# Retention and pooling mixer followed by a routed expert layer

A Trainium2 kernel in raw Bass, and a series of changes to it. Each change is traced through the code, then its result is given.

The mixer walks 32 row tiles of 128 rows, after a setup that handles the meta rows as tile -1, and the router, experts and combine stages follow it. The sync engine loads weight chunks, tables and rows; the scalar and vector engines split each weight chunk into a high and a low part, so that the tensor engine can form products in three passes. Within a tile the tensor engine projects, transposes and multiplies into eight PSUM banks, while the scalar, vector and gpsimd engines copy out, rotate, mask, normalise and subtract. The order is made by hand with counting semaphores: table loads count on `params0`, `params1` and `params`, finished weight splits on `w_lo`, and most other steps count one per tile.

## The inputs

The reference program's inputs, by name, type and shape:

~~~text
x: float32 [1, 4096, 1024]
meta_tokens: float32 [16, 1024]
ln_emb_g: float32 [1024]
ln_emb_b: float32 [1024]
w_in: float32 [1, 1024, 2048]
pool_w: float32 [1, 4, 128, 128]
pool_b: float32 [1, 4, 128]
pool_scale: float32 [1, 512]
w_out: float32 [1, 1024, 1024]
ln1_g: float32 [1, 1024]
ln1_b: float32 [1, 1024]
router_group_w: float32 [1, 1024, 4]
router_group_b: float32 [1, 4]
router_expert_w: float32 [1, 1024, 32]
router_expert_b: float32 [1, 32]
expert_w_gate: float32 [1, 32, 1024, 512]
expert_w_up: float32 [1, 32, 1024, 512]
expert_w_down: float32 [1, 32, 512, 1024]
ln2_g: float32 [1, 1024]
ln2_b: float32 [1, 1024]
~~~

## The kernel

This version passes the check below. Parts that the changes do not touch are left out, as marked.

~~~python
from contextlib import ExitStack
import numpy as np
import concourse.bass as bass
from concourse import mybir
ALU = mybir.AluOpType
ACT = mybir.ActivationFunctionType
AX = mybir.AxisListType
F32 = mybir.dt.float32
BF16 = mybir.dt.bfloat16
F16 = mybir.dt.float16
I32 = mybir.dt.int32
U32 = mybir.dt.uint32
P = 128
D = 1024
KT = D // P
SEQ = 4096
TILES = SEQ // P
N_META = 16
HEADS = 4
DK = 64
DV = 128
HALF = DK // 2
QK = 2 * HEADS * DK
RET = HEADS * DV
POOL_WINDOWS = (2, 4, 8, 16)
GROUPS_P = len(POOL_WINDOWS)
POOL = GROUPS_P * P
IN_COLS = QK + 2 * RET + POOL
BANK = 512
N_GROUPS = 4
PER_GROUP = 8
EXPERTS = N_GROUPS * PER_GROUP
LOGITS = N_GROUPS + EXPERTS
D_E = 512
HT = D_E // P
TOP = 2
BLOCKS = SEQ * TOP // P + EXPERTS
RUN_BLOCKS = BLOCKS + 1
TABLE = RUN_BLOCKS + 2
SLOT = 2 * KT * D_E + HT * D
PART = SLOT // 3
LN_EPS = 1e-5
GN_EPS = 1e-6
ALPHA = 2 ** 0.25
W_SCALE = 256.0
def shape_constants():
# ... lines 47 to 49 left out
    angle = (np.maximum(pos, 0)[:, :, None] * inv).astype(np.float64)
    cos = np.cos(angle).astype(np.float32).transpose(1, 0, 2)
    sin = np.sin(angle).astype(np.float32).transpose(1, 0, 2)
    log_g = np.log1p(-np.power(2.0, -5.0 - np.arange(HEADS)))
    decay = np.concatenate([np.exp((row[:, None] + 1) * log_g), np.exp(-(row[:, None] + 1) * log_g) * DK ** -0.5], 1)
    chunk = np.exp(P * log_g)
    chunk_decay = np.stack([np.repeat(chunk[2 * p:2 * p + 2], DK) for p in range(HEADS // 2)], 1)
    j, i = row[:, None], row[None, :]
    causal = (j <= i).astype(np.float32)
    band = np.stack([((i - j >= 0) & (i - j < w)) / w - (i == j) for w in POOL_WINDOWS], 1)
    band_prev = np.stack([(i - j + P < w) / w for w in POOL_WINDOWS], 1)
    return {
        "cos": np.ascontiguousarray(cos / W_SCALE, np.float32), "sin": np.ascontiguousarray(sin / W_SCALE, np.float32),
        "decay": decay.astype(np.float32), "chunk_decay": chunk_decay.astype(np.float32),
        "causal": causal, "band": band.astype(np.float32), "band_prev": band_prev.astype(np.float32),
        "ident": np.eye(P, dtype=np.float32), "meta_rows": (row >= P - N_META).astype(np.float32)[:, None],
        "before": (j < i).astype(np.float32),
# ... lines 67 to 83 left out
def run_tiles(eng, first, last, loop_from, loop_to, body):
    for t in range(first, loop_from):
        body(Tile(0, t))
    pairs = (loop_to - loop_from + 1) // 2
    with eng.Fori(0, pairs) as i:
        body(Tile(i, loop_from))
        body(Tile(i, loop_from + 1))
    for t in range(loop_to + 1, last + 1):
        body(Tile(0, t))
def wait_past(eng, sem, value):
    if not (isinstance(value, int) and value <= 0):
        eng.wait_ge(sem, value)
class Chain:
# ... lines 97 to 104 left out
class Memory:
    def __init__(self, nc, ctx):
        self.nc, self.ctx = nc, ctx
    def sb(self, name, shape, dt):
        return self.ctx.enter_context(self.nc.sbuf_tensor(name, shape, dt))
    def ps(self, name, shape, dt):
        return self.ctx.enter_context(self.nc.psum_tensor(name, shape, dt))
    def sem(self, name):
        return self.ctx.enter_context(self.nc.semaphore(name))
def mixer(nc, a, keep):
    ctx = ExitStack()
    with ctx:
# ... lines 117 to 125 left out
        CHUNKS = KT + KT // 2
# ... lines 127 to 130 left out
        ln1_g, ln1_b = m.sb("ln1_g", [P, D], F32), m.sb("ln1_b", [P, D], F32)
        cos, sin = m.sb("cos_sb", [P, TILES + 1, HALF], F32), m.sb("sin_sb", [P, TILES + 1, HALF], F32)
        decay = m.sb("decay_sb", [P, 2 * HEADS], F32)
        chunk_decay = m.sb("chunk_decay_sb", [P, 2], F32)
        causal = m.sb("causal_sb", [P, P], F32)
        band, band_prev = m.sb("band_sb", [P, GROUPS_P, P], F32), m.sb("band_prev_sb", [P, GROUPS_P, P], F32)
        ident = m.sb("ident_sb", [P, P], F32)
# ... lines 138 to 156 left out
        pooled_t = m.sb("pooled_t", [P, POOL], F32)
        pool_out = m.sb("pool_out", [P, POOL], F32)
        h1_t = m.sb("h1_t", [P, D], F32)
        stats = m.sb("stats", [P, 2, 2, 6], F32)
        moments = m.sb("moments", [P, 2, 2], F32)
        rstd = m.sb("rstd", [P, 2, 2], F32)
        g_stats = m.sb("g_stats", [P, HEADS, 6], F32)
        g_moments = m.sb("g_moments", [P, HEADS, 2], F32)
        g_rstd = m.sb("g_rstd", [P, 2, HEADS], F32)
        minus_half = m.sb("minus_half", [P, HEADS], F32)
        eps = m.sb("eps", [P, 3, HEADS], F32)
        bank = m.ps("bank", [P, 8, BANK], F32)
        QK_B, V_B, U_B, GATE_B, OUT_B, TR_B, TR2_B = 0, 1, 2, 3, 4, 6, 7
        weights_loaded = [m.sem(f"weights_loaded{s}") for s in range(len(chunk_at))]
        w_hi, w_lo = m.sem("w_hi"), m.sem("w_lo")
        params = m.sem("params")
        ready = m.sem("constants_ready")
        x_loaded = [m.sem(f"x_loaded{s}") for s in range(2)]
        stored = [m.sem(f"h1_stored{s}") for s in range(2)]
        names = ("stats0 rstd0 hdone htr hthi htlo qkdone vdone udone gatedone rotdone qkscaled vcopied ucopied "
                 "silu qktr qkt_copied bandmm band_copied scoremm masked poolmm pool_fin pool_hi pool_lo kvmm retmm "
                 "state_new gstats grstd ret_fin ret_tr ret_hi ret_lo outmm residual based stats1 rstd1 h1done h1hi h1lo h1tr "
                 "h1t_copied routermm logits_done").split()
        s = {n: m.sem(n) for n in names}
        dve_chain, pool_chain, passed = m.sem("dve_chain"), m.sem("pool_chain"), m.sem("passed")
        params0, params1 = m.sem("params0"), m.sem("params1")
        FIRST, LOOP_FROM, LOOP_TO = 0, 3, TILES - 2
        block = ctx.enter_context(nc.Block())
        @block.sync
        def _(sp):
            def param(dst, src, sem=params):
                sp.dma_start(dst, src).then_inc(sem, 16)
            def load_x(t, rows=None):
                if not (isinstance(t.i, int) and t.n < 1):
                    sp.wait_ge(s["hdone"], t.n)
                src = a["x"][bass.ds(t.n * P, P), :]
                sp.dma_start(x_in[:, t.slot, :], src).then_inc(x_loaded[t.slot], 16)
            w_in_v = a["w_in"].rearrange("(k p) n -> k p n", p=P)
            w_out_v = a["w_out"].rearrange("(k two p) n -> k p two n", p=P, two=2)
            def load_chunk(k):
                buffer, uses = chunk_buffer(k)
                if uses > 1:
                    sp.wait_ge(w_lo, 1 + max(j for j in range(k) if chunk_buffer(j)[0] == buffer))
                dst = chunk_at[buffer]
                if k < KT:
                    sp.dma_start(dst, w_in_v[k]).then_inc(weights_loaded[buffer], 16)
                else:
                    sp.dma_start(dst.rearrange("p (two n) -> p two n", two=2),
                                 w_out_v[k - KT]).then_inc(weights_loaded[buffer], 16)
            load_chunk(0)
            sp.wait_ge(ready, 1)
            sp.dma_start(x_in[P - N_META:P, 1, :], a["meta"]).then_inc(x_loaded[1], 16)
            param(ln0_g[:], a["ln0_g"].partition_broadcast(P), params0)
            param(ln0_b[:], a["ln0_b"].partition_broadcast(P), params0)
            param(ident[:], a["ident"], params0)
            param(meta_rows[:], a["meta_rows"], params0)
            load_chunk(1)
            load_x(Tile(0, 0))
            for k in range(2, KT):
                load_chunk(k)
            for dst, name in ((cos, "cos"), (sin, "sin"), (decay, "decay"), (chunk_decay, "chunk_decay")):
                param(dst[:], a[name], params1)
            for dst, name in ((causal, "causal"),
                              (band, "band"), (band_prev, "band_prev"), (pool_b, "pool_b"),
                              (pool_scale, "pool_scale")):
                param(dst[:], a[name])
            load_chunk(KT)
            load_chunk(KT + 1)
            param(pool_w[:], a["pool_w"].rearrange("g c d -> c g d"))
            param(ln1_g[:], a["ln1_g"].partition_broadcast(P))
            param(ln1_b[:], a["ln1_b"].partition_broadcast(P))
            param(router_w[:, :, 0:N_GROUPS], a["rg_w"].rearrange("(k p) n -> p k n", p=P))
            param(router_w[:, :, N_GROUPS:], a["re_w"].rearrange("(k p) n -> p k n", p=P))
            param(router_b[:, 0:N_GROUPS], a["rg_b"].partition_broadcast(P))
            param(router_b[:, N_GROUPS:], a["re_b"].partition_broadcast(P))
            load_x(Tile(0, 1))
            load_chunk(KT + 2)
            load_chunk(KT + 3)
            load_x(Tile(0, 2))
            def body(t):
                static = isinstance(t.i, int)
                if not static or t.n + 3 < TILES:
                    load_x(t + 3)
                if not static or t.n >= 1:
                    p = t - 1
                    rows = bass.ds(p.n * P, P)
                    sp.wait_ge(s["h1done"], p.n + 1)
                    sp.dma_start(keep["h1_dram"][rows, :], h1[:, p.slot, :]).then_inc(stored[p.slot], 16)
                    sp.wait_ge(s["h1hi"], p.n + 1)
                    sp.wait_ge(s["h1lo"], p.n + 1)
                    sp.dma_start(keep["parts_dram"][rows, :],
                                 stage[:, p.slot, D:2 * D].bitcast(BF16)).then_inc(stored[p.slot], 16)
            for t in range(0, 1):
                body(Tile(0, t))
            with sp.Fori(0, (TILES - 4) // 2) as i:
                body(Tile(i, 1))
                body(Tile(i, 2))
            for t in range(TILES - 3, TILES + 1):
                body(Tile(0, t))
            for slot in range(2):
                sp.wait_ge(stored[slot], TILES // 2 * 32)
        @block.gpsimd
        def _(pool):
# ... lines 260 to 270 left out
            def ln_rstd(which, count):
                pool.wait_ge(s[f"stats{which}"], count)
                inverse_root(rstd[:, which, 0:1], rstd[:, which, 1:2], moments[:, which, 1:2],
                             eps[:, which, 0:1], 1).then_inc(s[f"rstd{which}"], 1)
            def scale_qk(t, count):
                pool.wait_ge(s["rotdone"], count)
                nc.gpsimd.tensor_tensor(qk[:].rearrange("p (h d) -> p h d", d=DK),
                                        rot_a[:].rearrange("p (h d) -> p h d", d=DK),
                                        decay[:].unsqueeze(2).to_broadcast([P, 2 * HEADS, DK]),
                                        ALU.mult).then_inc(s["qkscaled"], 1)
            def body(t):
                static = isinstance(t.i, int)
                if not static or t.n < TILES:
                    if not static or t.n >= 0:
                        scale_qk(t, t.n + 2)
                    if not static or t.n + 1 < TILES:
                        ln_rstd(0, t.n + 3)
                if not static or t.n >= 1:
                    p = t - 1
                    ln_rstd(1, p.n + 1)
                if not static or t.n < TILES:
                    pool.wait_ge(s["gstats"], t.n + 1)
                    inverse_root(g_rstd[:, 0, :], g_rstd[:, 1, :], g_moments[:, :, 1], eps[:, 2, :],
                                 HEADS).then_inc(s["grstd"], 1)
                if not static or t.n >= 1:
                    pool.wait_ge(s["h1done"], p.n + 1)
                    pool.wait_ge(s["h1hi"], p.n + 1)
                    nc.gpsimd.tensor_tensor(h1_parts[1][:, p.slot, :], h1[:, p.slot, :], h1_parts[0][:, p.slot, :],
                                            ALU.subtract).then_inc(s["h1lo"], 1)
            ln_rstd(0, 1)
            ln_rstd(0, 2)
            pool.wait_ge(params1, 16 * 4)
            scale_qk(Tile(0, -1), 1)
            for t in range(LOOP_FROM):
                body(Tile(0, t))
            base, STEPS = chain.steps, 3
            with pool.Fori(0, (LOOP_TO - LOOP_FROM + 1) // 2) as i:
                for k in range(2):
                    chain.base, chain.steps = base + i * (2 * STEPS) + STEPS * k, 0
                    body(Tile(i, LOOP_FROM + k))
                    assert chain.steps == STEPS
            chain.base, chain.steps = base + (LOOP_TO - LOOP_FROM + 1) * STEPS, 0
            for t in range(LOOP_TO + 1, TILES + 1):
                body(Tile(0, t))
        @block.scalar
        def _(act):
            def split_weights(ks):
                for k in ks:
                    buffer, uses = chunk_buffer(k)
                    act.wait_ge(weights_loaded[buffer], 16 * uses)
                    if k == KT:
                        act.wait_ge(w_lo, len(chunk_at))
                    if k < KT:
                        dst = w_in[0][:, k, :]
                    else:
                        dst = w_out[0][:, 2 * (k - KT):2 * (k - KT) + 2, :].rearrange("p two n -> p (two n)")
                    nc.scalar.activation(dst, chunk_at[buffer], ACT.Copy, scale=W_SCALE).then_inc(w_hi, 1)
# ... lines 328 to 330 left out
            def h_high(t):
                copy_out(h_t[0][:], bank[:, TR_B:TR_B + 2, :].rearrange("p b n -> p (b n)"), "htr", t.n + 2, "hthi")
            def body(t):
                static = isinstance(t.i, int)
                main = not static or t.n < TILES
                p, pp = t - 1, t - 2
                if main:
                    act.wait_ge(s["kvmm"], t.n + 1)
                    if not static or t.n > 0:
                        act.wait_ge(s["retmm"], t.n)
                    copy_out(v[:], bank[:, V_B, :], "vdone", t.n + 2, "vcopied", 1 / W_SCALE)
                if not static or 1 <= t.n <= TILES:
                    if not static or t.n > 1:
                        act.wait_ge(s["outmm"], p.n)
                    copy_out(mix_t[0][:, 0:RET], bank[:, TR_B, :], "ret_tr", p.n + 1, "ret_hi")
                if not static or t.n >= 2:
                    if not static or t.n > 2:
                        act.wait_ge(s["routermm"], pp.n)
                    copy_out(h1_t[:], bank[:, OUT_B:OUT_B + 2, :].rearrange("p b n -> p (b n)"), "h1tr", pp.n + 1,
                             "h1t_copied")
                if main:
                    if not static or t.n >= 2:
                        act.wait_ge(stored[t.slot], 32 * t.half)
                    act.wait_ge(s["hdone"], t.n + 2)
                    nc.scalar.activation(h1[:, t.slot, :], h[:, t.slot, :], ACT.Copy,
                                         scale=ALPHA * W_SCALE).then_inc(s["based"], 1)
                    if not static or t.n > 0:
                        act.wait_ge(s["bandmm"], t.n)
                    copy_out(u[:, t.slot, :], bank[:, U_B, :], "udone", t.n + 2, "ucopied", 1 / W_SCALE)
                    act.wait_ge(s["gatedone"], t.n + 1)
                    if not static or t.n > 0:
                        act.wait_ge(s["ret_fin"], t.n)
                    nc.scalar.activation(gate[:], bank[:, GATE_B, :], ACT.Silu, scale=1 / W_SCALE).then_inc(s["silu"], 1)
                    if not static or t.n + 1 < TILES:
                        h_high(t + 1)
                    act.wait_ge(s["qktr"], t.n + 1)
                    pairs = bank[:, TR_B, :].rearrange("p (j n) -> p j n", j=4)
                    nc.scalar.activation(k_t[:], pairs[:, 2:4, :], ACT.Copy).then_inc(s["qkt_copied"], 1)
                    nc.scalar.activation(q_t[0:DK, 0, :, :], pairs[0:DK, 0:2, :], ACT.Copy).then_inc(s["qkt_copied"], 1)
                    nc.scalar.activation(q_t[DK:P, 1, :, :], pairs[DK:P, 0:2, :], ACT.Copy).then_inc(s["qkt_copied"], 1)
                    copy_out(pooled_t[:], bank[:, TR2_B, :], "bandmm", t.n + 1, "band_copied")
                    copy_out(mix_t[0][:, RET:], pool_out[:], "pool_fin", t.n + 1, "pool_hi")
                if not static or 1 <= t.n <= TILES:
                    act.wait_ge(s["h1done"], p.n + 1)
                    nc.scalar.activation(h1_parts[0][:, p.slot, :], h1[:, p.slot, :], ACT.Copy).then_inc(s["h1hi"], 1)
            split_weights(range(2))
            h_high(Tile(0, -1))
            split_weights(range(2, KT))
            copy_out(v[:], bank[:, V_B, :], "vdone", 1, "vcopied", 1 / W_SCALE)
            copy_out(u[:, 1, :], bank[:, U_B, :], "udone", 1, "ucopied", 1 / W_SCALE)
            h_high(Tile(0, 0))
            split_weights(range(KT, CHUNKS))
            act.wait_ge(ready, 3)
            act.wait_ge(w_lo, CHUNKS)
            run_tiles(act, FIRST, TILES + 1, LOOP_FROM, LOOP_TO, body)
        @block.vector
        def _(dve):
            chain = Chain(dve, dve_chain)
            def low(dst, full, high, wait, count, done):
                dve.wait_ge(s[wait], count)
                nc.vector.tensor_tensor(dst, full, high, ALU.subtract).then_inc(s[done], 1)
            def split_weights(ks):
                for k in ks:
                    if k < KT:
                        hi, lo = (w_in[q][:, k, :] for q in range(2))
                    else:
                        j = 2 * (k - KT)
                        hi, lo = (w_out[q][:, j:j + 2, :].rearrange("p two n -> p (two n)") for q in range(2))
                    buffer, uses = chunk_buffer(k)
                    dve.wait_ge(weights_loaded[buffer], 16 * uses)
                    dve.wait_ge(w_hi, k + 1)
                    nc.vector.scalar_tensor_tensor(out=lo, in0=chunk_at[buffer], scalar=W_SCALE, in1=hi,
                                                   op0=ALU.mult, op1=ALU.subtract).then_inc(w_lo, 1)
            def ln_stats(which, src):
                nc.vector.bn_stats(stats[:, which, 0, :], src[:, 0:BANK])
                chain.link(nc.vector.bn_stats(stats[:, which, 1, :], src[:, BANK:D]), passed)
                return nc.vector.bn_aggr(moments[:, which, :], stats[:, which, :, :])
            def ln_apply(which, dst, src, g, b):
                chain.link(nc.vector.scalar_tensor_tensor(out=dst, in0=src, scalar=moments[:, which, 0:1], in1=g,
# ... lines 410 to 412 left out
            def ln0_stats(t):
                dve.wait_ge(x_loaded[t.slot], 16 * ((t + 1).half + 1))
                ln_stats(0, x_in[:, t.slot, :]).then_inc(s["stats0"], 1)
            def ln0_apply(t):
                if not (isinstance(t.i, int) and t.n < 1):
                    dve.wait_ge(s["htr"], t.n)
                    if not (isinstance(t.i, int) and t.n < 2):
                        dve.wait_ge(s["based"], t.n - 1)
                dve.wait_ge(s["rstd0"], t.n + 2)
                ins = ln_apply(0, h[:, t.slot, :], x_in[:, t.slot, :], ln0_g[:], ln0_b[:])
                return ins
            def rotate(t):
                dve.wait_ge(s["qkdone"], t.n + 2)
                if not (isinstance(t.i, int) and t.n < 0):
                    dve.wait_ge(s["qkscaled"], t.n + 1)
                x = bank[:, QK_B, :].rearrange("p (h s f) -> p h s f", s=2, f=HALF)
                o = rot_a[:].rearrange("p (h s f) -> p h s f", s=2, f=HALF)
                o2 = rot_b[:].rearrange("p (h s f) -> p h s f", s=2, f=HALF)
                c = cos[:, bass.ds(t.n + 1, 1), :].to_broadcast([P, 2 * HEADS, HALF])
                sn = sin[:, bass.ds(t.n + 1, 1), :].to_broadcast([P, 2 * HEADS, HALF])
                nc.vector.tensor_tensor(o[:, :, 0, :], x[:, :, 0, :], c, ALU.mult)
                nc.vector.tensor_tensor(o[:, :, 1, :], x[:, :, 1, :], c, ALU.mult)
# ... lines 435 to 438 left out
            def h_low(t):
                low(h_t[1][:], bank[:, TR_B:TR_B + 2, :].rearrange("p b n -> p (b n)"), h_t[0][:], "hthi",
                    t.n + 2, "htlo")
            def new_state(t):
                dve.wait_ge(s["kvmm"], t.n + 2)
                if not (isinstance(t.i, int) and t.n < 0):
                    dve.wait_ge(s["retmm"], t.n + 1)
                chain.link(nc.vector.tensor_tensor(state[:], state[:],
                                                   bank[:, GATE_B, 0:2 * DV].rearrange("p (j n) -> p j n", j=2), ALU.add))
                nc.vector.tensor_tensor(state[:], state[:], chunk_decay[:].unsqueeze(2).to_broadcast([P, 2, DV]),
                                        ALU.mult).then_inc(s["state_new"], 1)
            def body(t):
# ... lines 451 to 472 left out
                if main:
                    dve.wait_ge(s["scoremm"], t.n + 1)
                    nc.vector.tensor_tensor(scores[:], bank[:, QK_B, :].rearrange("p (h n) -> p h n", h=HEADS),
                                            causal[:].unsqueeze(1).to_broadcast([P, HEADS, P]),
                                            ALU.mult).then_inc(s["masked"], 1)
                    dve.wait_ge(s["poolmm"], t.n + 1)
# ... lines 479 to 497 left out
                    dve.wait_ge(s["rstd1"], p.n + 1)
                    ln_apply(1, h1[:, p.slot, :], h1[:, p.slot, :], ln1_g[:], ln1_b[:]).then_inc(s["h1done"], 1)
                if main:
                    low(mix_t[1][:, RET:], pool_out[:], mix_t[0][:, RET:], "pool_hi", t.n + 1, "pool_lo")
                    dve.wait_ge(s["grstd"], t.n + 1)
                    if not static or t.n > 0:
                        dve.wait_ge(s["ret_tr"], t.n)
                    for hd in range(HEADS):
                        cols = slice(hd * DV, (hd + 1) * DV)
                        ins = nc.vector.tensor_scalar(ret[:, cols], bank[:, U_B, cols], g_moments[:, hd, 0:1],
                                                      g_rstd[:, 0, hd:hd + 1], ALU.subtract, ALU.mult)
                    chain.link(ins)
                    dve.wait_ge(s["silu"], t.n + 1)
                    nc.vector.tensor_tensor(ret[:], ret[:], gate[:], ALU.mult).then_inc(s["ret_fin"], 1)
            dve.wait_ge(ready, 3)
            dve.wait_ge(params0, 16 * 4)
            ln0_stats(Tile(0, -1))
            chain.link(ln0_apply(Tile(0, -1)))
            nc.vector.tensor_scalar(h[:, 1, :], h[:, 1, :], meta_rows[:, 0:1], None, ALU.mult).then_inc(s["hdone"], 1)
            split_weights(range(2))
            h_low(Tile(0, -1))
            split_weights(range(2, 4))
            ln0_stats(Tile(0, 0))
            ln0_apply(Tile(0, 0)).then_inc(s["hdone"], 1)
            split_weights(range(4, KT))
            dve.wait_ge(params1, 16 * 4)
            rotate(Tile(0, -1))
            new_state(Tile(0, -1))
            h_low(Tile(0, 0))
            split_weights(range(KT, CHUNKS))
            dve.wait_ge(params, 16 * 12)
            for t in range(LOOP_FROM):
                body(Tile(0, t))
            base, STEPS = chain.steps, 9
            with dve.Fori(0, (LOOP_TO - LOOP_FROM + 1) // 2) as i:
                for k in range(2):
                    chain.base, chain.steps = base + i * (2 * STEPS) + STEPS * k, 0
                    body(Tile(i, LOOP_FROM + k))
                    assert chain.steps == STEPS, chain.steps
            chain.base, chain.steps = base + (LOOP_TO - LOOP_FROM + 1) * STEPS, 0
            for t in range(LOOP_TO + 1, TILES + 2):
                body(Tile(0, t))
        @block.tensor
        def _(pe):
            def three_passes(dst, lhs, rhs, kts, done):
                last = kts - 1
                for k in range(kts):
                    nc.tensor.matmul(dst, lhs(0, k), rhs(0, k), start=k == 0, stop=False)
                    nc.tensor.matmul(dst, lhs(0, k), rhs(1, k), start=False, stop=False)
                for k in range(kts):
                    ins = nc.tensor.matmul(dst, lhs(1, k), rhs(0, k), start=False, stop=k == last)
                if done is not None:
                    ins.then_inc(s[done], 1)
            def transpose_h(t):
                pe.wait_ge(s["hdone"], t.n + 2)
                if not (isinstance(t.i, int) and t.n < 0):
                    pe.wait_ge(s["htlo"], t.n + 1)
                if not (isinstance(t.i, int) and t.n < 2):
                    pe.wait_ge(s["ret_lo"], t.n - 1)
                    if not (isinstance(t.i, int) and t.n < 3):
                        pe.wait_ge(s["logits_done"], t.n - 2)
                for k in range(KT):
                    ins = nc.tensor.transpose(bank[:, TR_B + k // 4, (k % 4) * P:(k % 4 + 1) * P],
                                              h[:, t.slot, k * P:(k + 1) * P], ident[:])
                ins.then_inc(s["htr"], 1)
# ... lines 563 to 565 left out
            def kv_products(t):
                pe.wait_ge(s["qkscaled"], t.n + 2)
                pe.wait_ge(s["vcopied"], t.n + 2)
                for hd in range(HEADS):
                    r, j = hd % 2, hd // 2
                    ins = nc.tensor.matmul(bank[r * DK:(r + 1) * DK, GATE_B, j * DV:(j + 1) * DV],
                                           qk[:, (HEADS + hd) * DK:(HEADS + hd + 1) * DK],
                                           v[:, hd * DV:(hd + 1) * DV], start=True, stop=True)
                ins.then_inc(s["kvmm"], 1)
            def body(t):
# ... lines 576 to 590 left out
                    ins.then_inc(s["ret_tr"], 1)
                if not static or t.n >= 2:
                    pe.wait_ge(s["h1done"], pp.n + 1)
                    for k in range(KT):
                        ins = nc.tensor.transpose(bank[:, OUT_B + k // 4, (k % 4) * P:(k % 4 + 1) * P],
                                                  h1[:, pp.slot, k * P:(k + 1) * P], ident[:])
                    ins.then_inc(s["h1tr"], 1)
                if main:
                    if static and t.n == 0:
                        pe.wait_ge(s["ucopied"], 1)
                    project(U_B, QK + 2 * RET, "udone")
                if not static or t.n >= 2:
                    pe.wait_ge(s["h1t_copied"], pp.n + 1)
                    for k in range(KT):
                        ins = nc.tensor.matmul(bank[:, TR2_B, 0:LOGITS], h1_t[:, k * P:(k + 1) * P], router_w[:, k, :],
                                               start=k == 0, stop=k == KT - 1)
                    ins.then_inc(s["routermm"], 1)
                if main:
                    pe.wait_ge(s["state_new"], t.n + 1)
                    project(GATE_B, QK + RET, "gatedone")
                    if not static or t.n + 1 < TILES:
                        transpose_h(t + 1)
                if not static or 1 <= t.n <= TILES:
                    pe.wait_ge(s["ret_lo"], p.n + 1)
                    pe.wait_ge(s["pool_lo"], p.n + 1)
                    if static and t.n == 1:
                        pe.wait_ge(w_lo, CHUNKS)
                    for half in range(2):
                        three_passes(bank[:, OUT_B + half, :], lambda q, k: mix_t[q][:, k * P:(k + 1) * P],
                                     lambda q, k: w_out[q][:, k, half * BANK:(half + 1) * BANK], KT,
                                     "outmm" if half else None)
                if main:
                    pe.wait_ge(s["qkscaled"], t.n + 2)
                    if not static or t.n + 1 < TILES:
                        pe.wait_ge(s["htlo"], t.n + 3)
                    else:
                        pe.wait_ge(s["logits_done"], pp.n + 1)
                    for j in range(4):
                        ins = nc.tensor.transpose(bank[:, TR_B, j * P:(j + 1) * P], qk[:, j * P:(j + 1) * P], ident[:])
                    ins.then_inc(s["qktr"], 1)
                    pe.wait_ge(s["ucopied"], t.n + 2)
                    for g in range(GROUPS_P):
                        cols = slice(g * P, (g + 1) * P)
                        nc.tensor.matmul(bank[:, TR2_B, cols], u[:, t.slot, cols], band[:, g, :], start=True, stop=False)
                        ins = nc.tensor.matmul(bank[:, TR2_B, cols], u[:, p.slot, cols], band_prev[:, g, :],
                                               start=False, stop=True)
                    ins.then_inc(s["bandmm"], 1)
                    pe.wait_ge(s["qkt_copied"], 3 * t.n + 3)
                    pe.wait_ge(s["rotdone"], t.n + 2)
                    for hd in range(HEADS):
                        ins = nc.tensor.matmul(bank[:, QK_B, hd * P:(hd + 1) * P], k_t[:, hd // 2, :],
                                               q_t[:, hd % 2, hd // 2, :], start=True, stop=True)
# ... lines 643 to 647 left out
                        cols = slice(g * P, (g + 1) * P)
                        ins = nc.tensor.matmul(bank[:, V_B, cols], pool_w[:, g, :], pooled_t[:, cols],
                                               start=True, stop=True)
                    ins.then_inc(s["poolmm"], 1)
                    pe.wait_ge(s["masked"], t.n + 1)
                    for hd in range(HEADS):
                        cols = slice(hd * DV, (hd + 1) * DV)
                        nc.tensor.matmul(bank[:, U_B, cols], scores[:, hd, :], v[:, cols], start=True, stop=False)
                        ins = nc.tensor.matmul(bank[:, U_B, cols], q_t[:, hd % 2, hd // 2, :],
                                               state[:, hd // 2, :], start=False, stop=True)
                    ins.then_inc(s["retmm"], 1)
            pe.wait_ge(params0, 16 * 4)
            transpose_h(Tile(0, -1))
            pe.wait_ge(s["htlo"], 1)
            for k in range(KT):
                pe.wait_ge(w_lo, k + 1)
                for b, col, done in ((QK_B, 0, "qkdone"), (V_B, QK, "vdone"), (U_B, QK + 2 * RET, "udone")):
                    for q_h, q_w in ((0, 0), (0, 1), (1, 0)):
                        ins = nc.tensor.matmul(bank[:, b, :], h_t[q_h][:, k * P:(k + 1) * P],
                                               w_in[q_w][:, k, col:col + BANK], start=k == 0 and q_h + q_w == 0,
                                               stop=k == KT - 1 and q_h == 1)
                    if k == KT - 1:
                        ins.then_inc(s[done], 1)
            transpose_h(Tile(0, 0))
            kv_products(Tile(0, -1))
            pe.wait_ge(params, 16 * 12)
            run_tiles(pe, FIRST, TILES + 1, LOOP_FROM, LOOP_TO, body)
def weight_slots(nc, ctx):
    m = Memory(nc, ctx)
    raw = m.sb("raw", [P, 2 * SLOT], F32)
    return {
        "raw": raw, "hi": raw[:].bitcast(BF16),
        "lo": m.sb("w_low", [P, 2 * SLOT], BF16),
        "ident": [m.sb(f"ident_{q}", [P, P], dt) for q, dt in enumerate((BF16, F16))],
        "loaded": [[m.sem(f"w_loaded{i}{j}") for j in range(3)] for i in range(2)],
        "low": m.sem("w_low_made"),
    }
def load_expert(eng, a, w, e, free=None):
    sources = (("w_gate", D_E), ("w_up", D_E), ("w_down", D))
    for part, (name, width) in enumerate(sources):
        at = e.slot * SLOT + part * PART
        if free is not None:
            eng.wait_ge(free[0][part], free[1])
        src = a[name].rearrange("e (k p) n -> e p k n", p=P)[bass.ds(e.n, 1), :, :, :].squeeze(0)
        eng.dma_start(w["raw"][:, at:at + PART].rearrange("p (k n) -> p k n", n=width),
                      src).then_inc(w["loaded"][e.slot][part], 16)
def low_parts(eng, engine, w, slot, count):
    for part in range(3):
        at = slot * SLOT + part * PART
        eng.wait_ge(w["loaded"][slot][part], 16 * count)
        engine.tensor_tensor(w["lo"][:, at:at + PART], w["raw"][:, at:at + PART],
                             w["hi"][:, 2 * at + 1:2 * (at + PART):2], ALU.subtract).then_inc(w["low"], 1)
def router(nc, a, keep, w):
    ctx = ExitStack()
    with ctx:
        m = Memory(nc, ctx)
        T, G, J, E = TILES, N_GROUPS, PER_GROUP, EXPERTS
# ... lines 705 to 738 left out
        HOT = 6
# ... lines 740 to 752 left out
        BIG = 1e9
# ... lines 754 to 777 left out
        def _(dve):
            chain = Chain(dve, step)
            L = chain.link
# ... lines 781 to 901 left out
def experts(nc, a, keep, w):
    ctx = ExitStack()
    with ctx:
        m = Memory(nc, ctx)
        w_lo, w_hi, ident = w["lo"], w["hi"], w["ident"]
        xg = m.sb("xg", [P, 2, 2 * D], BF16)
        x_t = [m.sb(f"x_t{q}", [P, 2, D], dt) for q, dt in enumerate((BF16, F16))]
# ... lines 909 to 916 left out
        GATE_B, UP_B, Y_B = 0, 1, 2
# ... lines 918 to 947 left out
        def _(dve):
            low_parts(dve, nc.vector, w, 1, 1)
            with dve.Fori(1, EXPERTS // 2) as i:
                for slot in range(2):
                    low_parts(dve, nc.vector, w, slot, i + 1)
# ... lines 953 to 962 left out
            def body(b):
                gather(b + 2)
                pool.wait_ge(s["silu"], b.n + 1)
                pool.wait_ge(s["upcopied"], b.n + 1)
                wait_past(pool, s["hidlo"], b.n)
                nc.gpsimd.tensor_tensor(hid[:], silu_g[:], up[:], ALU.mult).then_inc(s["hid"], 1)
                pool.wait_ge(s["hidhi"], b.n + 1)
                nc.gpsimd.tensor_tensor(hid_parts[1][:], hid[:], hid_parts[0][:], ALU.subtract).then_inc(s["hidlo"], 1)
# ... lines 971 to 1000 left out
            def body(b, before=True):
                copy_x(b + 1)
                act.wait_ge(s["gate"], b.n + 1)
                wait_past(act, s["hid"], b.n)
                nc.scalar.activation(silu_g[:], bank[:, GATE_B, :], ACT.Silu).then_inc(s["silu"], 1)
                if before:
                    hid_out(b - 1)
                copy_out(up[:], bank[:, UP_B, :], "up", b.n + 1, "upcopied")
                act.wait_ge(s["hid"], b.n + 1)
                wait_past(act, s["htr"], b.n)
                nc.scalar.activation(hid_parts[0][:], hid[:], ACT.Copy).then_inc(s["hidhi"], 1)
                if before:
                    y_out(b - 1)
# ... lines 1014 to 1027 left out
        def _(pe):
# ... lines 1029 to 1036 left out
            def passes(dst, lhs, at, stride, kts, done):
                hi = lambda k: w_hi[:, bass.ds(at * 2 + (2 * k * stride + 1), BANK, step=2)]
                lo = lambda k: w_lo[:, bass.ds(at + k * stride, BANK)]
                for k in range(kts):
                    nc.tensor.matmul(dst, lhs(0, k), hi(k), start=k == 0, stop=False)
# ... lines 1042 to 1065 left out
            def body(b, before=True):
                at, part = where(b)
                transpose_x(b + 1)
                x = lambda q, k: x_t[q][:, b.slot, k * P:(k + 1) * P]
                pe.wait_ge(w["low"], part + 1)
                pe.wait_ge(s["xt_copied"], 2 * b.n + 2)
                wait_past(pe, s["silu"], b.n)
                passes(bank[:, GATE_B, :], x, at, D_E, KT, "gate")
                if before:
                    transpose_hid(b - 1)
                pe.wait_ge(w["low"], part + 2)
                wait_past(pe, s["upcopied"], b.n)
                passes(bank[:, UP_B, :], x, at + PART, D_E, KT, "up")
                if before:
                    down(b - 1, *where(b - 1))
# ... lines 1081 to 1091 left out
def combine(nc, a, keep):
    ctx = ExitStack()
    with ctx:
# ... lines 1095 to 1103 left out
        minus_half, eps = m.sb("c_minus_half", [P, 1], F32), m.sb("c_eps", [P, 1], F32)
        s = {n: m.sem("c_" + n) for n in "indexed weighted mixed stats rstd done ready params pool dve passed gone".split()}
        gathered = [m.sem(f"c_gathered{i}") for i in range(2)]
        loaded = [m.sem(f"c_loaded{i}") for i in range(2)]
# ... lines 1108 to 1110 left out
        def _(sp):
# ... lines 1112 to 1115 left out
            def store(t):
                sp.wait_ge(s["done"], t.n + 1)
                sp.dma_start(a["out"][bass.ds(t.n * P, P), :], mixed[:, t.slot, :]).then_inc(stored[t.slot], 16)
            sp.dma_start(g[:], a["ln2_g"].partition_broadcast(P)).then_inc(s["params"], 16)
            sp.dma_start(b[:], a["ln2_b"].partition_broadcast(P)).then_inc(s["params"], 16)
            load(Tile(0, 0))
            load(Tile(0, 1))
# ... lines 1123 to 1167 left out
        def _(dve):
            chain = Chain(dve, s["dve"])
            STEPS = 4
            dve.wait_ge(s["params"], 32)
            def body(t, later):
                slot = t.slot
                out = mixed[:, slot, :]
                dve.wait_ge(s["weighted"], t.n + 1)
                if later:
                    dve.wait_ge(stored[slot], 16 * t.half)
                chain.link(nc.vector.scalar_tensor_tensor(out=out, in0=rows[:, slot, 1, :],
                                                          scalar=keep["pair_w"][:, 1, bass.ds(t.n, 1)],
                                                          in1=rows[:, slot, 0, :], op0=ALU.mult, op1=ALU.add))
                dve.wait_ge(loaded[slot], 16 * t.half + 16)
                ins = nc.vector.scalar_tensor_tensor(out=out, in0=h1[:, slot, :], scalar=ALPHA, in1=out, op0=ALU.mult,
                                                     op1=ALU.add)
                ins.then_inc(s["mixed"], 1)
                dve.wait_ge(s["mixed"], t.n + 1)
                nc.vector.bn_stats(stats[:, 0, :], mixed[:, slot, 0:BANK])
                chain.link(nc.vector.bn_stats(stats[:, 1, :], mixed[:, slot, BANK:D]), s["passed"])
                nc.vector.bn_aggr(moments[:], stats[:]).then_inc(s["stats"], 1)
                dve.wait_ge(s["stats"], t.n + 1)
                chain.link(nc.vector.scalar_tensor_tensor(out=out, in0=out, scalar=moments[:, 0:1], in1=g[:],
                                                          op0=ALU.subtract, op1=ALU.mult))
                dve.wait_ge(s["rstd"], t.n + 1)
                nc.vector.scalar_tensor_tensor(out=out, in0=out, scalar=rstd[:, 0:1], in1=b[:], op0=ALU.mult,
                                               op1=ALU.add).then_inc(s["done"], 1)
            body(Tile(0, 0), False)
            body(Tile(0, 1), False)
            STEPS = chain.steps // 2
# ... lines 1198 to 1202 left out
def program(nc, a, stop=None):
    with ExitStack() as ctx:
        sb = lambda name, shape, dt: ctx.enter_context(nc.sbuf_tensor(name, shape, dt))
        keep = {
# ... lines 1207 to 1215 left out
            "h1_dram": nc.dram_tensor("h1_dram", [SEQ, D], F32, kind="Internal").ap(),
            "parts_dram": nc.dram_tensor("parts_dram", [SEQ, 2 * D], BF16, kind="Internal").ap(),
            "y_dram": nc.dram_tensor("y_dram", [RUN_BLOCKS * P, D], F32, kind="Internal").ap(),
# ... lines 1219 to 1240 left out
def kernel(**inputs):
# ... lines 1242 to 1245 left out
    a = {k[3:]: nc.dram_tensor(k, v.shape, mybir.dt.from_np(v.dtype), kind="ExternalInput").ap()
         for k, v in arrays.items()}
    a["out"] = nc.dram_tensor("out", [SEQ, D], F32, kind="ExternalOutput").ap()
# ... lines 1249 to 1252 left out
~~~

## The check

Each version is built for the chip and then run in the instruction-level simulator with its race detector on. The run must end, and the outputs must be finite and agree with the reference within bounds. A version can fail by a data race (a PSUM bank conflict among them), a semaphore race, a deadlock, NaN or inf, wrong values, a read of memory that it has not written, or a refusal by the build. The simulator fills memory that was never written with NaN and refuses most reads of bytes that still belong to an earlier tile.

## Change 1, to the kernel above

~~~diff
--- before.py
+++ after.py
@@ -525,7 +525,6 @@
             new_state(Tile(0, -1))
             h_low(Tile(0, 0))
             split_weights(range(KT, CHUNKS))
-            dve.wait_ge(params, 16 * 12)
             for t in range(LOOP_FROM):
                 body(Tile(0, t))
             base, STEPS = chain.steps, 9
~~~

The change removes the vector engine's `dve.wait_ge(params, 16 * 12)`, which stood between its setup and its first `body` call. Two things are to be checked: whether everything the vector `body` reads before its `scoremm` wait is ordered by an earlier wait, and whether `scoremm` reaching `t.n + 1` implies that `causal`, `pool_b`, `pool_scale`, `ln1_g`, `ln1_b` and `router_b` have all landed.

The helpers that the vector block defines ahead of `body` read `ln0_g` and `ln0_b` in `ln0_apply`, `cos` and `sin` in `rotate`, and `chunk_decay` in `new_state`. Those tables count on `params0` and `params1`, and the vector setup still waits for `16 * 4` on each. The tables on `params` that the vector engine reads meet tensor products instead. In tile 0 no such product precedes the scores: the `poolmm` matmuls are issued behind the score matmuls, `outmm` starts at tile 1 and `routermm` at tile 2.

The loads on `params` are 5 from the tuple, `pool_w`, `ln1_g`, `ln1_b`, two for `router_w` and two for `router_b`: 12, or 192. `pe.wait_ge(params, 16 * 12)` stands before the tensor engine's `run_tiles`, and its printed setup issues no score matmul. By the Trainium skill's page "DMA: Bandwidth & Descriptors", a full count means that all the data landed. So `scoremm` at 1 implies all twelve loads. Every later vector read follows that wait in the vector engine's own order.

Verdict: it passes the check.

Result: the version passed the check.

## Change 2, to the kernel above

~~~diff
--- before.py
+++ after.py
@@ -220,8 +220,8 @@
                               (band, "band"), (band_prev, "band_prev"), (pool_b, "pool_b"),
                               (pool_scale, "pool_scale")):
                 param(dst[:], a[name])
-            load_chunk(KT)
-            load_chunk(KT + 1)
+            for k in range(KT, CHUNKS):
+                load_chunk(k)
             param(pool_w[:], a["pool_w"].rearrange("g c d -> c g d"))
             param(ln1_g[:], a["ln1_g"].partition_broadcast(P))
             param(ln1_b[:], a["ln1_b"].partition_broadcast(P))
@@ -230,8 +230,6 @@
             param(router_b[:, 0:N_GROUPS], a["rg_b"].partition_broadcast(P))
             param(router_b[:, N_GROUPS:], a["re_b"].partition_broadcast(P))
             load_x(Tile(0, 1))
-            load_chunk(KT + 2)
-            load_chunk(KT + 3)
             load_x(Tile(0, 2))
             def body(t):
                 static = isinstance(t.i, int)
@@ -613,8 +611,6 @@
                 if not static or 1 <= t.n <= TILES:
                     pe.wait_ge(s["ret_lo"], p.n + 1)
                     pe.wait_ge(s["pool_lo"], p.n + 1)
-                    if static and t.n == 1:
-                        pe.wait_ge(w_lo, CHUNKS)
                     for half in range(2):
                         three_passes(bank[:, OUT_B + half, :], lambda q, k: mix_t[q][:, k * P:(k + 1) * P],
                                      lambda q, k: w_out[q][:, k, half * BANK:(half + 1) * BANK], KT,
@@ -670,7 +666,8 @@
                         ins.then_inc(s[done], 1)
             transpose_h(Tile(0, 0))
             kv_products(Tile(0, -1))
-            pe.wait_ge(params, 16 * 12)
+            pe.wait_ge(w_lo, CHUNKS)
+            pe.wait_ge(params, 16 * 16)
             run_tiles(pe, FIRST, TILES + 1, LOOP_FROM, LOOP_TO, body)
 def weight_slots(nc, ctx):
     m = Memory(nc, ctx)
~~~

The change issues all the `w_out` chunks ahead of `pool_w`, moves the tensor engine's `w_lo` wait in front of its loop, and raises its `params` wait to `16 * 16`. Two things are to be checked: whether the loads that increment `params` add up to the count the tensor engine waits for, and whether `w_lo` can reach `CHUNKS` before any tensor `body` runs.

The loads that increment `params` are `causal`, `band`, `band_prev`, `pool_b` and `pool_scale`, then `pool_w`, `ln1_g` and `ln1_b`, then two for `router_w` and two for `router_b`. That is 12 loads of 16, or 192. `cos`, `sin`, `decay` and `chunk_decay` still pass `params1`, and the sync `body` increments only `x_loaded` and `stored`. `pe.wait_ge(params, 16 * 16)` asks for 256, which is 64 more than ever arrives.

`w_lo` reaches `CHUNKS`, 12, inside the vector setup. That setup needs `qkdone` at 1, `kvmm` at 1 and, through the scalar engine, `htr` at 2. The tensor setup supplies all three before the moved wait, so the `w_lo` wait passes without any tensor `body`.

The tensor engine then stops at `params` and never enters `run_tiles`. The scalar `body` waits for `vdone` at 2, and setup gave 1. The gpsimd `body` waits for `rotdone` at 2, whose `rotate` needs a second `qkdone`. None of these engines adds to `params`, so the kernel deadlocks.

Verdict: it deadlocks.

Result: the version deadlocked.

~~~text
DeadlockException: Deadlock detected!
simulate(): machine quiescent with 28 timeline(s) still parked — deadlock:
  core 0 I-1302: parked on SemWait { wait: SyncWait { sync_type: semaphore, id: 108, ant_name: Some("params"), wait_mode: sem_ge_imm, wait_value: Some(256), wait_reg: None }, receive_overhead_ns: 12 }
  core 0 I-206: parked on SemWait { wait: SyncWait { sync_type: semaphore, id: 124, ant_name: Some("rotdone"), wait_mode: sem_ge_imm, wait_value: Some(2), wait_reg: None }, receive_overhead_ns: 35 }
  core 0 I-208: parked on DeviceAcquire { device: Engine { engine: Pool, component: WAIT_STAGE }, role: OTHER, parts: DeviceParts { mask: 65535, mode: 0 } }
  core 0 I-210: parked on DeviceAcquire { device: Engine { engine: Pool, component: WAIT_STAGE }, role: OTHER, parts: DeviceParts { mask: 65535, mode: 0 } }
[cut]
~~~

## Change 3, to the kernel above

~~~diff
--- before.py
+++ after.py
@@ -220,8 +220,8 @@
                               (band, "band"), (band_prev, "band_prev"), (pool_b, "pool_b"),
                               (pool_scale, "pool_scale")):
                 param(dst[:], a[name])
-            load_chunk(KT)
-            load_chunk(KT + 1)
+            for k in range(KT, CHUNKS):
+                load_chunk(k)
             param(pool_w[:], a["pool_w"].rearrange("g c d -> c g d"))
             param(ln1_g[:], a["ln1_g"].partition_broadcast(P))
             param(ln1_b[:], a["ln1_b"].partition_broadcast(P))
@@ -230,8 +230,6 @@
             param(router_b[:, 0:N_GROUPS], a["rg_b"].partition_broadcast(P))
             param(router_b[:, N_GROUPS:], a["re_b"].partition_broadcast(P))
             load_x(Tile(0, 1))
-            load_chunk(KT + 2)
-            load_chunk(KT + 3)
             load_x(Tile(0, 2))
             def body(t):
                 static = isinstance(t.i, int)
~~~

The change has the sync engine issue all the `w_out` chunks in one loop ahead of `pool_w`, instead of issuing the last two after `load_x(Tile(0, 1))`. Two things are to be checked: whether each `w_lo` wait in `load_chunk` can be met without any load now queued behind it, and whether each `chunk_at` buffer has been read by both `split_weights` functions before it is overwritten.

A wait in `load_chunk(k)` asks for `w_lo` of one more than an earlier chunk index, so at most 11. The vector engine makes those counts in its setup, ahead of `dve.wait_ge(params, 16 * 12)`. On the way it needs `params0`, `params1`, the meta rows, `load_x(Tile(0, 0))` and earlier chunks, all issued before the load that waits. It also needs `qkdone` and `kvmm` at 1 and `hthi` at 2, which come from the tensor and scalar setups. The tensor engine waits for `params` only after `kv_products(Tile(0, -1))`. Nothing on this path needs `pool_w`, the router tables or `load_x(Tile(0, 1))`, so the loop drains and the later loads follow.

The overwrite of a buffer is held by the same `w_lo` wait wherever the call stands. `w_lo` at j + 1 is raised by the vector split of chunk j, which has itself waited for `w_hi` at j + 1, raised by the scalar split. Both reads of chunk j are therefore complete before the new load is issued. The scalar engine's `act.wait_ge(w_lo, CHUNKS)` and the tensor engine's wait at tile 1 remain, so users of the split weights keep their order.

Verdict: it passes the check.

Result: the version passed the check.

## Change 4, on top of change 3

~~~diff
--- before.py
+++ after.py
@@ -523,7 +523,6 @@
             new_state(Tile(0, -1))
             h_low(Tile(0, 0))
             split_weights(range(KT, CHUNKS))
-            dve.wait_ge(params, 16 * 12)
             for t in range(LOOP_FROM):
                 body(Tile(0, t))
             base, STEPS = chain.steps, 9
~~~

The change removes the vector engine's `dve.wait_ge(params, 16 * 12)` before its first `body` call, with the `w_out` chunks already issued ahead of `pool_w`. Two things are to be checked: whether the tensor engine's own `params` wait reaches each vector read of `causal`, `pool_b`, `pool_scale`, `ln1_g`, `ln1_b` and `router_b` through a semaphore, and whether vector reads ahead of `scoremm` need only tables awaited earlier.

Seven `params` loads stand behind the `w_out` loop: `pool_w`, `ln1_g`, `ln1_b`, two for `router_w` and two for `router_b`. With the five ahead of it they make 12 loads and 192. The loop's `w_lo` waits need at most 11, which the vector setup supplies with help only from the other engines' setups, so 192 arrives. `pe.wait_ge(params, 16 * 12)` precedes every tensor `body`. The score matmuls of tile 0 thus start after the full total, and the vector engine waits for `scoremm` at 1 directly before reading `causal`. The `poolmm` wait follows it. The `ln1_g` and `ln1_b` reads stand behind `rstd1` for row `p`, and `routermm` first counts at tile 2. All come later in the vector engine's order.

Ahead of `scoremm`, `ln0_apply` takes `ln0_g` and `ln0_b`, `rotate` takes `cos` and `sin`, and `new_state` takes `chunk_decay`. The setup waits `dve.wait_ge(params0, 16 * 4)` and `dve.wait_ge(params1, 16 * 4)` match four loads each and cover them. In tile 0 no `poolmm`, `outmm` or logits exist before the scores, so the vector engine has no use for a table on `params` there.

Verdict: it passes the check.

Result: the version passed the check.
